# Rework of the HGRN2 head's score tree: diagonal and pair level through elementwise products and a ones matmul, the 16-token tail gathered in one matmul, levels regrouped

A Trainium2 kernel in Tile, reviewed for correctness before it was run.

## The reference

~~~python
import math
import jax, jax.numpy as jnp
from jax import lax
import numpy as np
D_MODEL = 2048
BATCH = 1
SEQ = 256
DEPTH = 2
N_META = 16
EXPAND = 2
MIX_WIDTH = EXPAND * D_MODEL
A_HEADS = 16
A_DK = 128
A_DV = 128
A_WIDTH = A_HEADS * A_DV
A_CHUNK = 64
B_HEADS = 16
B_KV_HEADS = 4
B_GROUP = B_HEADS // B_KV_HEADS
B_HEAD_DIM = 128
B_WIDTH = B_HEADS * B_HEAD_DIM
WINDOW = 128
C_HEAD_DIM = 128
C_HEADS = MIX_WIDTH // (2 * C_HEAD_DIM)
C_WIDTH = C_HEADS * 2 * C_HEAD_DIM
Q_BLOCK = 128
N_EVEN = (DEPTH + 1) // 2
N_ODD = DEPTH // 2
EVEN_SIZES = (A_HEADS * A_DK, A_HEADS * A_DK, A_HEADS * A_DK, A_WIDTH, A_WIDTH,
              B_WIDTH, B_KV_HEADS * B_HEAD_DIM, B_KV_HEADS * B_HEAD_DIM, B_WIDTH)
EVEN_IN = 3 * A_HEADS * A_DK + 2 * A_WIDTH + 2 * B_WIDTH + 2 * B_KV_HEADS * B_HEAD_DIM
ODD_IN = 4 * C_WIDTH
EPS = 1e-6
NEG = -1e30
kernel_name = "hybrid_hgrn2_swa_diffattn_encoder"
def rms_norm(t, g):
    tf = t.astype(jnp.float32)
    y = tf * lax.rsqrt(jnp.mean(tf * tf, axis=-1, keepdims=True) + EPS) * g.astype(jnp.float32)
    return y.astype(t.dtype)
def alibi_slopes(n):
    return jnp.exp2(-8.0 * jnp.arange(1, n + 1, dtype=jnp.float32) / n)
def split_cols(z, sizes):
    out, start = [], 0
    for s in sizes:
        out.append(z[..., start:start + s])
        start += s
    return out
def hgrn2_chunk_scan(q, logf, v):
    Bn, H, Lp, dk = q.shape
    dv = v.shape[-1]
    n = Lp // A_CHUNK
    k = -jnp.expm1(logf)
    def chunks(t):
        return t.reshape(Bn, H, n, A_CHUNK, t.shape[-1]).transpose(2, 0, 1, 3, 4)
    tril = jnp.tril(jnp.ones((A_CHUNK, A_CHUNK), dtype=bool))
    def step(S, blk):
        qc, lc, kc, vc = blk
        b = jnp.cumsum(lc, axis=2)
        o = jnp.einsum('bhtk,bhkv->bhtv', qc * jnp.exp(b), S)
        decay = jnp.exp(jnp.minimum(b[:, :, :, None, :] - b[:, :, None, :, :], 0.0))
        scores = jnp.einsum('bhtk,bhsk,bhtsk->bhts', qc, kc, decay)
        scores = jnp.where(tril, scores, 0.0)
        o = o + jnp.einsum('bhts,bhsv->bhtv', scores, vc)
        b_last = b[:, :, -1:, :]
        S = S * jnp.exp(b_last).transpose(0, 1, 3, 2)
        S = S + jnp.einsum('bhsk,bhsv->bhkv', kc * jnp.exp(b_last - b), vc)
        return S, o
    S0 = jnp.zeros((Bn, H, dk, dv), jnp.float32)
    _, o = lax.scan(step, S0, (chunks(q), chunks(logf), chunks(k), chunks(v)))
    return o.transpose(1, 2, 0, 3, 4).reshape(Bn, H, Lp, dv)
def hgrn2_bidir(q, zf, zb, v, lb):
    pad = (-N_META) % A_CHUNK
    lb = lb.astype(jnp.float32)
    def log_forget(z, lbd):
        lbd = lbd[None, :, None, :]
        return jnp.logaddexp(jnp.log(lbd), jnp.log1p(-lbd) + jax.nn.log_sigmoid(z.astype(jnp.float32)))
    def padt(t):
        return jnp.pad(t, ((0, 0), (0, 0), (pad, 0), (0, 0)))
    def flip(t):
        return jnp.flip(t, axis=2)
    qp, vp = padt(q), padt(v)
    lf, lbk = padt(log_forget(zf, lb[0])), padt(log_forget(zb, lb[1]))
    o_f = hgrn2_chunk_scan(qp, lf, vp)
    o_b = flip(hgrn2_chunk_scan(flip(qp), flip(lbk), flip(vp)))
    return (o_f + o_b)[:, :, pad:]
def window_attention(q, k, v, sink):
    Bn, Hk, G, L, d = q.shape
    nb = -(-L // WINDOW)
    Lq = nb * WINDOW
    scale = d ** -0.5
    slopes = alibi_slopes(B_HEADS).reshape(1, Hk, G, 1, 1, 1)
    qb = jnp.pad(q, ((0, 0), (0, 0), (0, 0), (0, Lq - L), (0, 0))).reshape(Bn, Hk, G, nb, WINDOW, d)
    def band(t):
        tp = jnp.pad(t, ((0, 0), (0, 0), (WINDOW, Lq - L + WINDOW), (0, 0)))
        tp = tp.reshape(Bn, Hk, nb + 2, WINDOW, t.shape[-1])
        return jnp.concatenate([tp[:, :, :-2], tp[:, :, 1:-1], tp[:, :, 2:]], axis=3)
    kw, vw = band(k), band(v)
    tq = jnp.arange(Lq).reshape(nb, WINDOW)
    ts = (jnp.arange(nb)[:, None] - 1) * WINDOW + jnp.arange(3 * WINDOW)[None, :]
    dist = jnp.abs(tq[:, :, None] - ts[:, None, :])
    valid = (dist <= WINDOW) & (ts[:, None, :] >= N_META) & (ts[:, None, :] < L)
    s_w = jnp.einsum('bhgnqd,bhnkd->bhgnqk', qb, kw).astype(jnp.float32) * scale - slopes * dist
    s_w = jnp.where(valid, s_w, NEG)
    dist_m = jnp.minimum(jnp.abs(tq[:, :, None] - jnp.arange(N_META)[None, None, :]), WINDOW)
    km, vm = k[:, :, :N_META], v[:, :, :N_META]
    s_m = jnp.einsum('bhgnqd,bhmd->bhgnqm', qb, km).astype(jnp.float32) * scale - slopes * dist_m
    s_sink = jnp.broadcast_to(sink.astype(jnp.float32).reshape(1, Hk, G, 1, 1, 1), s_m.shape[:-1] + (1,))
    p = jax.nn.softmax(jnp.concatenate([s_sink, s_m, s_w], axis=-1), axis=-1)
    p_m = p[..., 1:1 + N_META].astype(v.dtype)
    p_w = p[..., 1 + N_META:].astype(v.dtype)
    o = jnp.einsum('bhgnqm,bhmd->bhgnqd', p_m, vm) + jnp.einsum('bhgnqk,bhnkd->bhgnqd', p_w, vw)
    return o.reshape(Bn, Hk, G, Lq, d)[:, :, :, :L]
def diff_attention(q, k, v, lam):
    Bn, H, _, L, d = q.shape
    nb = -(-L // Q_BLOCK)
    Lq = nb * Q_BLOCK
    scale = d ** -0.5
    slopes = alibi_slopes(H).reshape(1, H, 1, 1, 1)
    qb = jnp.pad(q, ((0, 0), (0, 0), (0, 0), (0, Lq - L), (0, 0)))
    qb = qb.reshape(Bn, H, 2, nb, Q_BLOCK, d).transpose(3, 0, 1, 2, 4, 5)
    tq = jnp.arange(Lq).reshape(nb, Q_BLOCK)
    ts = jnp.arange(L)
    def block(args):
        qblk, tblk = args
        s = jnp.einsum('bhjqd,bhjkd->bhjqk', qblk, k).astype(jnp.float32) * scale
        s = s - slopes * jnp.abs(tblk[:, None] - ts[None, :])
        p = jax.nn.softmax(s, axis=-1)
        w = (p[:, :, 0] - lam * p[:, :, 1]).astype(v.dtype)
        return jnp.einsum('bhqk,bhkv->bhqv', w, v)
    o = lax.map(block, (qb, tq))
    return o.transpose(1, 2, 0, 3, 4).reshape(Bn, H, Lq, v.shape[-1])[:, :, :L]
def even_mixer(h, w_in, w_out, lb, a_norm, sink):
    Bn, L, _ = h.shape
    z = jnp.einsum('bld,de->ble', h, w_in)
    aq, afw, abw, ai, ag, bq, bk, bv, bg = split_cols(z, EVEN_SIZES)
    def heads(t, n):
        return t.reshape(Bn, L, n, -1).transpose(0, 2, 1, 3)
    a = hgrn2_bidir(heads(aq, A_HEADS), heads(afw, A_HEADS), heads(abw, A_HEADS), heads(ai, A_HEADS), lb)
    a = rms_norm(a, a_norm)
    a = a.transpose(0, 2, 1, 3).reshape(Bn, L, A_WIDTH).astype(h.dtype) * jax.nn.silu(ag)
    q = bq.reshape(Bn, L, B_KV_HEADS, B_GROUP, B_HEAD_DIM).transpose(0, 2, 3, 1, 4)
    o = window_attention(q, heads(bk, B_KV_HEADS), heads(bv, B_KV_HEADS), sink)
    o = o.transpose(0, 3, 1, 2, 4).reshape(Bn, L, B_WIDTH) * jax.nn.silu(bg)
    return jnp.einsum('ble,ed->bld', jnp.concatenate([a, o], axis=-1), w_out)
def odd_mixer(h, w_in, w_out, lam_vecs, c_norm, layer_idx):
    Bn, L, _ = h.shape
    z = jnp.einsum('bld,de->ble', h, w_in)
    cq, ck, cv, cg = split_cols(z, (C_WIDTH, C_WIDTH, C_WIDTH, C_WIDTH))
    q = cq.reshape(Bn, L, C_HEADS, 2, C_HEAD_DIM).transpose(0, 2, 3, 1, 4)
    k = ck.reshape(Bn, L, C_HEADS, 2, C_HEAD_DIM).transpose(0, 2, 3, 1, 4)
    v = cv.reshape(Bn, L, C_HEADS, 2 * C_HEAD_DIM).transpose(0, 2, 1, 3)
    lam_init = 0.8 - 0.6 * math.exp(-0.3 * layer_idx)
    lv = lam_vecs.astype(jnp.float32)
    lam = jnp.exp(jnp.sum(lv[0] * lv[1])) - jnp.exp(jnp.sum(lv[2] * lv[3])) + lam_init
    o = diff_attention(q, k, v, lam)
    o = rms_norm(o, c_norm) * (1.0 - lam_init)
    o = o.transpose(0, 2, 1, 3).reshape(Bn, L, C_WIDTH) * jax.nn.silu(cg)
    return jnp.einsum('ble,ed->bld', o, w_out)
def setup_inputs(seed: int = 0) -> dict:
    key = jax.random.key(seed)
    ks = jax.random.split(key, 16)
    f32 = jnp.float32
    nrm = lambda k, s: jax.random.normal(k, s, f32)
    return {
        "x": nrm(ks[0], (BATCH, SEQ, D_MODEL)),
        "meta_tokens": nrm(ks[1], (N_META, D_MODEL)),
        "norm_a": 1.0 + 0.02 * nrm(ks[2], (N_EVEN, D_MODEL)),
        "w_in_a": nrm(ks[3], (N_EVEN, D_MODEL, EVEN_IN)) * D_MODEL ** -0.5,
        "w_out_a": nrm(ks[4], (N_EVEN, MIX_WIDTH, D_MODEL)) * MIX_WIDTH ** -0.5,
        "hgrn_lb": nrm(ks[5], (2, N_EVEN, A_HEADS * A_DK)),
        "hgrn_norm": 1.0 + 0.02 * nrm(ks[6], (N_EVEN, A_DV)),
        "sink_logits": nrm(ks[7], (N_EVEN, B_HEADS)),
        "norm_c": 1.0 + 0.02 * nrm(ks[8], (N_ODD, D_MODEL)),
        "w_in_c": nrm(ks[9], (N_ODD, D_MODEL, ODD_IN)) * D_MODEL ** -0.5,
        "w_out_c": nrm(ks[10], (N_ODD, MIX_WIDTH, D_MODEL)) * MIX_WIDTH ** -0.5,
        "diff_lambda": 0.1 * nrm(ks[11], (N_ODD, 4, C_HEAD_DIM)),
        "diff_norm": 1.0 + 0.02 * nrm(ks[12], (N_ODD, 2 * C_HEAD_DIM)),
        "final_norm": 1.0 + 0.02 * nrm(ks[13], (D_MODEL,)),
    }
def reference(x, meta_tokens, norm_a, w_in_a, w_out_a, hgrn_lb, hgrn_norm, sink_logits,
              norm_c, w_in_c, w_out_c, diff_lambda, diff_norm, final_norm):
    Bn = x.shape[0]
    meta = jnp.broadcast_to(meta_tokens.astype(x.dtype)[None], (Bn, N_META, D_MODEL))
    h = jnp.concatenate([meta, x], axis=1)
    lbs = jnp.cumsum(jax.nn.softmax(hgrn_lb.astype(jnp.float32), axis=1), axis=1)
    lbs = lbs - lbs[:, :1]
    for layer in range(DEPTH):
        i = layer // 2
        if layer % 2 == 0:
            h = h + even_mixer(rms_norm(h, norm_a[i]), w_in_a[i], w_out_a[i],
                               lbs[:, i].reshape(2, A_HEADS, A_DK), hgrn_norm[i], sink_logits[i])
        else:
            h = h + odd_mixer(rms_norm(h, norm_c[i]), w_in_c[i], w_out_c[i],
                              diff_lambda[i], diff_norm[i], layer)
    return rms_norm(h, final_norm)[:, N_META:]
_drawn_inputs = setup_inputs
def setup_inputs(seed=0):
    import zlib
    import numpy as np
    out = dict(_drawn_inputs(seed))
    spreads = {}
    factors = {'hgrn_norm': 5.993,
     'sink_logits': 8.0,
     'norm_c': 4.314,
     'diff_norm': 8.0,
     'final_norm': 2.777}
    for name, (base, spread) in spreads.items():
        noise = np.random.default_rng([zlib.crc32(name.encode()), seed]).standard_normal(out[name].shape)
        drawn = base * np.exp(spread * noise) if base else spread * noise
        out[name] = __import__('jax').numpy.asarray(drawn.astype(out[name].dtype))
    for name, factor in factors.items():
        out[name] = (out[name] * factor).astype(out[name].dtype)
    return out
~~~

## The kernel before

This version passed the check below.

Parts that the change does not touch are left out, as marked.

~~~python
import math
from contextlib import ExitStack, nullcontext
import numpy as np
import concourse.bass as bass
from concourse import mybir
F32 = mybir.dt.float32
F32R = mybir.dt.float32r
U8 = mybir.dt.uint8
AF = mybir.ActivationFunctionType
ALU = mybir.AluOpType
AX = mybir.AxisListType
PSUM = bass.MemoryType.PSUM
P = 128
D = 2048
NM = 16
T = 256
L = NM + T
NJ = D // P
WIN = 128
HA = 16
HB = 16
KVB = 4
HC = 16
EPS = 1e-6
SCALE = 1.0 / math.sqrt(128.0)
RS = math.sqrt(128.0)
LAM_INIT = 0.8 - 0.6 * math.exp(-0.3)
BIG = -1e30
LEV = (1, 2, 4, 8, 16, 32, 64)
SLOPES = [float(np.exp2(np.float32(-8.0) * np.float32(i + 1) / np.float32(16))) for i in range(16)]
def even_tiles():
    out = []
    for h in range(HA):
        out += [("zf", h, 16 + h), ("zb", h, 32 + h), ("q", h, h), ("v", h, 48 + h), ("g", h, 64 + h)]
    for g in range(KVB):
        out += [("bk", g, 96 + g)]
        for u in range(4):
            out += [("bq", 4 * g + u, 80 + 4 * g + u)]
        out += [("bv", g, 100 + g)]
        for u in range(4):
            out += [("bg", 4 * g + u, 104 + 4 * g + u)]
    return out
def odd_tiles():
    out = []
    for h in range(HC):
        out += [("q", 2 * h, 2 * h), ("q", 2 * h + 1, 2 * h + 1)]
        out += [("k", 2 * h, 32 + 2 * h), ("k", 2 * h + 1, 33 + 2 * h)]
        out += [("v", 2 * h, 64 + 2 * h), ("v", 2 * h + 1, 65 + 2 * h)]
        out += [("g", 2 * h, 96 + 2 * h), ("g", 2 * h + 1, 97 + 2 * h)]
    return out
def constants():
    s = np.arange(P)
    t = np.arange(P)
    masks = np.zeros((P, len(LEV), P), np.float32)
    for i, m in enumerate(LEV):
        same = (s[:, None] // (2 * m)) == (t[None, :] // (2 * m))
        if m > 1:
            same &= (s[:, None] // m) != (t[None, :] // m)
        masks[:, i] = same
    sa = np.arange(L)
    def neg_b(tq):
        d = np.abs(tq[:, None] - sa[None, :]).astype(np.float32)
        r = np.where(d <= WIN, -d, np.float32(BIG))
        r[:, :NM] = -np.minimum(d[:, :NM], WIN)
        return r.astype(np.float32)
    c = np.zeros((P, 5 * L), np.float32)
    c[:, 0:L] = neg_b(np.arange(P))
    c[:, L : 2 * L] = neg_b(P + np.arange(P))
    c[:64, 2 * L : 3 * L] = neg_b(2 * P + np.tile(np.arange(NM), 4))
    for i in range(2):
        tq = NM + i * P + np.arange(P)
        c[:, (3 + i) * L : (4 + i) * L] = -np.abs(tq[:, None] - sa[None, :])
    ident = np.eye(P, dtype=np.float32)
    sl = np.zeros((P, KVB), np.float32)
    for g in range(KVB):
        for u in range(4):
            sl[u * NM : (u + 1) * NM, g] = np.float32(SLOPES[4 * g + u] * RS)
    cf = np.concatenate([c, ident, sl], axis=1)
    return masks, np.ascontiguousarray(cf)
NCF = 5 * L + P + KVB
def view(ap, off, dims):
    return bass.AP(tensor=ap.tensor, offset=ap.offset + off, ap=[list(ap.ap[0])] + [list(d) for d in dims])
class Trunk:
    def __init__(self, ctx, tc, ins, out):
        self.tc, self.nc, self.ins, self.out = tc, tc.nc, ins, out
        def pool(name, bufs, **kw):
            return ctx.enter_context(tc.tile_pool(name=name, bufs=bufs, **kw))
# ... lines 88 to 95 left out
        self.psum = {
            "pj": pool("pj", 3, space=PSUM),
            "sc": pool("sc", 2, space=PSUM),
            "tr": pool("tr", 2, space=PSUM),
            "o": pool("op", 1, space=PSUM),
# ... lines 101 to 108 left out
    def ps(self, which):
        return self.psum[which].tile([P, 512], F32, tag=which, name=self.nm("ps" + which))
    def one(self, tag, dims, dtype=F32):
        return self.w1.tile([P] + dims, dtype, tag=tag, name=self.nm(tag))
    def two(self, tag, dims, dtype=F32):
        return self.w2.tile([P] + dims, dtype, tag=tag, name=self.nm(tag))
    def setup(self):
        nc, ins, c = self.nc, self.ins, self.const
        self.exp_tables()
        vec = c.tile([P, 2 * NJ + 1 + 2 + 32 + 16 + 4], F32, tag="vec", name="vec")
        nc.scalar.dma_start(vec, ins["vec"])
        self.hT = self.big.tile([P, NJ, L], F32, tag="hT", name="hT")
        self.first = [self.wr.tile([P, 2048], F32, tag="wr", name=self.nm("wr")) for _ in range(2)]
        for q in range(4):
            s = slice(q * 512, q * 512 + 512)
            for u in range(2):
                nc.sync.dma_start(self.first[u][:, s], ins["w_in_a"][u][:, s])
                j = 4 * q + 2 * u
                nc.sync.dma_start(self.hT[:, j : j + 2, :], ins["hT"][:, j : j + 2, :])
        self.ga, self.gc = vec[:, 0:16], vec[:, 16:32]
        self.gn = vec[:, 32:33]
# ... lines 130 to 133 left out
        self.eps = c.tile([P, 1], F32, tag="eps", name="eps")
        nc.vector.memset(self.eps, EPS)
        vS = c.tile([P, 2 * P], F32R, tag="vS", name="vS")
        wS = c.tile([P, 512], F32R, tag="wS", name="wS")
        zero = self.one("X1", [512])
        nc.vector.memset(zero, 0.0)
        nc.vector.tensor_copy(vS, zero[:, : 2 * P])
        nc.vector.tensor_copy(wS, zero)
        self.vS, self.wS = vS[:80], wS[:80]
        ps = self.ps("tr")
        for _ in range(8):
            nc.tensor.matmul(ps, lhsT=vS[:, :P], rhs=wS, start=True, stop=True)
        self.onesr = c.tile([P, P], F32R, tag="onesr", name="onesr")
        self.kT = c.tile([P, P], F32, tag="kT", name="kT")
        nc.vector.memset(self.kT, 0.0)
        self.qT = c.tile([P, 3, NM], F32, tag="qT", name="qT")
        nc.vector.memset(zero, 1.0)
        nc.vector.tensor_copy(self.onesr, zero[:, :P])
    def setup_even(self):
        nc, ins, c = self.nc, self.ins, self.const
        cf = c.tile([P, NCF], F32, tag="cf", name="cf")
        mf = self.one("X3", [len(LEV), P])
        with self.tc.issue_after(self.loaded.ins):
            nc.sync.dma_start(cf, ins["cf"])
            nc.sync.dma_start(mf, ins["masks"])
        self.negB = [cf[:, 0:L], cf[:, L : 2 * L], cf[:64, 2 * L : 3 * L]]
        self.negC = [cf[:, 3 * L : 4 * L], cf[:, 4 * L : 5 * L]]
        self.ident = cf[:, 5 * L : 5 * L + P]
        self.slT = cf[:64, 5 * L + P :]
        self.masks = c.tile([P, len(LEV), P], U8, tag="masks", name="masks")
        nc.gpsimd.tensor_copy(self.masks, mf)
    def lower_bounds(self):
        nc, c = self.nc, self.const
        e, s = self.one("qt", [32]), self.one("qth", [32])
        nc.vector.tensor_tensor(e, self.lb0, self.lb0, op=ALU.subtract)
        nc.scalar.activation(e, e, AF.Exp)
        nc.vector.reciprocal(s, e)
        nc.vector.tensor_tensor(e, e, s, op=ALU.mult)
        self.lb = c.tile([P, 32], F32, tag="lb", name="lb")
        nc.vector.tensor_tensor(self.lb, e, e, op=ALU.subtract)
        self.lb1 = c.tile([P, 32], F32, tag="lb1", name="lb1")
        nc.vector.tensor_scalar(self.lb1, self.lb, -1.0, 1.0, op0=ALU.mult, op1=ALU.add)
    def setup_odd(self):
        nc, ins, c = self.nc, self.ins, self.const
        lv = self.one("X1", [512])
        nc.sync.dma_start(lv, ins["lamv"])
        pr = self.one("X7", [2, 128])
        lv4 = lv.rearrange("p (a b d) -> p a b d", a=2, b=2)
        nc.vector.tensor_tensor(pr, lv4[:, :, 0, :], lv4[:, :, 1, :], op=ALU.mult)
        ls = c.tile([P, 2], F32, tag="lsum", name="lsum")
        nc.vector.tensor_reduce(ls, pr, axis=AX.X, op=ALU.add)
        nc.scalar.activation(ls, ls, AF.Exp)
        self.nlam = c.tile([P, 1], F32, tag="nlam", name="nlam")
        nc.vector.tensor_tensor(self.nlam, ls[:, 1:2], ls[:, 0:1], op=ALU.subtract)
        nc.vector.tensor_scalar(self.nlam, self.nlam, -LAM_INIT, None, op0=ALU.add)
        self.dn = c.tile([P, 2], F32, tag="dn", name="dn")
        nc.vector.tensor_scalar(self.dn, self.dn0, 1.0 - LAM_INIT, None, op0=ALU.mult)
    def exp_tables(self):
        return self.tc.keep_in_program_order(self.nc.scalar.preload_act_table_set("natural_log_exp_and_others"))
    def prenorm(self, g, between=None):
        nc = self.nc
        self.hh = self.big.tile([P, NJ, L], F32R, tag="hh", name=self.nm("hh"))
        self.hl = self.big.tile([P, NJ, L], F32R, tag="hl", name=self.nm("hl"))
        for j in range(NJ):
            src = self.hT[:, j, :]
            last = nc.scalar.mul(self.hh[:, j, :], src, g[:, j : j + 1])
            nc.vector.scalar_tensor_tensor(
                self.hl[:, j, :], src, g[:, j : j + 1], self.hh[:, j, :].bitcast(F32), op0=ALU.mult, op1=ALU.subtract
            )
            if between:
                between(j)
        return last
    def stats(self, last):
        nc = self.nc
        part = self.one("X2", [4, L])
        for c in range(4):
            src = self.hT[:, 4 * c : 4 * c + 4, :]
            sq = part if c == 0 else self.one("X1", [4, L])
            if c < 2:
                nc.gpsimd.tensor_tensor(sq, src, src, op=ALU.mult)
            else:
                with self.tc.issue_after(last.ins):
                    nc.scalar.activation(sq, src, AF.Square)
            if c:
                (nc.vector if c == 3 else nc.gpsimd).tensor_tensor(part, part, sq, op=ALU.add)
        nc.vector.tensor_tensor(part[:, :2], part[:, :2], part[:, 2:], op=ALU.add)
        nc.vector.tensor_tensor(part[:, 0], part[:, 0], part[:, 1], op=ALU.add)
        ms = self.ps("tr")
        ones = self.one("u2_0", [P])
        nc.gpsimd.memset(ones, 1.0)
        nc.tensor.matmul(ms[:, :L], lhsT=ones, rhs=part[:, 0], start=True, stop=True)
        self.rstd = self.big.tile([P, L], F32, tag="rstd", name=self.nm("rstd"))
        nc.scalar.activation(self.rstd, ms[:, :L], AF.Ln, bias=self.eps, scale=1.0 / D)
        nc.scalar.activation(self.rstd, self.rstd, AF.Exp, scale=-0.5)
    def start(self, gen):
        self.gens.append(gen)
    def tick(self):
        for g in list(self.gens):
            if next(g, self) is self:
                self.gens.remove(g)
    def drain(self):
        while self.gens:
            self.tick()
    def product(self, *args, **kw):
        if self.products == 16:
            self.products = 0
            self.tick()
        self.nc.tensor.matmul(*args, **kw)
        self.products += 1
    def split(self, hi, lo, src, low=None):
        self.nc.scalar.copy(hi, src)
        (low or self.nc.vector).tensor_tensor(lo, src, hi.bitcast(F32), op=ALU.subtract)
    def parts(self):
        return [self.ws.tile([P, 1024], F32R, tag=t, name=self.nm(t)) for t in ("wh", "wl")]
# ... lines 248 to 251 left out
    def load(self, src, pieces=1):
        raw = self.wr.tile([P, 2048], F32, tag="wr", name=self.nm("wr"))
        n = 2048 // pieces
        for i in range(pieces):
            self.loaded = self.nc.sync.dma_start(raw[:, i * n : i * n + n], src[:, i * n : i * n + n])
        return raw
    def weights(self, src, pieces=1):
        raw = self.load(src, pieces)
        return [self.half(raw, 0), self.half(raw, 1)]
    def run(self, plan):
        srcs = [u for u in plan if isinstance(u, tuple)]
        ready = {}
        def prepare(i):
            if i < len(srcs) and i not in ready:
                ready[i] = self.weights(srcs[i][0], 1 if i else 2)
        i = 0
# ... lines 268 to 275 left out
    def three(self, ps, a, b, first, last):
        mm = self.nc.tensor.matmul
        mm(ps, lhsT=a[0], rhs=b[0], start=first, stop=False)
        mm(ps, lhsT=a[0], rhs=b[1], start=False, stop=False)
        return mm(ps, lhsT=a[1], rhs=b[0], start=False, stop=last)
    def eight(self, ps, w, bh, bl, first, last):
        t = [slice(k * P, k * P + P) for k in range(8)]
# ... lines 283 to 293 left out
    def scaled(self, dst, ps, lo_tok=0):
        self.nc.vector.tensor_tensor(dst, ps[:, : L - lo_tok], self.rstd[:, lo_tok:], op=ALU.mult)
        return dst
    def token_major(self, vT, v, col):
        yield
        self.to_tokens(vT, v, col)
    def to_tokens(self, vT, v, col):
        nc = self.nc
        ps = self.ps("tr")
        for i in range(3):
            r = P if i < 2 else NM
            nc.tensor.transpose(ps[:r, i * P : i * P + P], vT[:, i * P : i * P + r], self.ident)
        c = slice(col, col + P)
        self.split(v[:, 0, 0:2, c], v[:, 1, 0:2, c], ps[:, 0 : 2 * P].rearrange("p (a b) -> p a b", a=2))
        src = ps[:NM, 2 * P : 3 * P]
        nc.scalar.copy(self.vS[0:NM, c], src)
        nc.scalar.copy(self.vS[32 : 32 + NM, c], src)
        nc.vector.tensor_tensor(self.vS[64 : 64 + NM, c], src, self.vS[0:NM, c].bitcast(F32), op=ALU.subtract)
    def stack(self, src, w):
        nc = self.nc
        nc.scalar.copy(self.wS[0:NM, :w], src)
        nc.scalar.copy(self.wS[64 : 64 + NM, :w], src)
        nc.vector.tensor_tensor(self.wS[32 : 32 + NM, :w], src, self.wS[0:NM, :w].bitcast(F32), op=ALU.subtract)
    def rms(self, sqs, n, width):
        nc = self.nc
        ms = self.ps("tr")
        for i, sq in enumerate(sqs):
            nc.tensor.matmul(ms[:, :n], lhsT=self.onesr, rhs=sq, start=i == 0, stop=i == len(sqs) - 1)
        r = self.one("u2_1", [L])
        nc.scalar.activation(r[:, :n], ms[:, :n], AF.Ln, bias=self.eps, scale=1.0 / width)
        nc.scalar.activation(r[:, :n], r[:, :n], AF.Exp, scale=-0.5)
        return r
    def new_mix(self):
        return [self.mixp.tile([P, 8, L], F32R, tag=t, name=self.nm(t)) for t in ("mh", "ml")]
    def head_a(self, h, mix, slot):
        nc = self.nc
        s = {}
        def forget(d):
            def done(ps):
                self.start(gates(d, self.scaled(self.two("z", [L]), ps)))
            return done
        def gates(d, z):
            yield
            if d == 0:
                FK, KQ = self.one("X1", [2, 2, L]), self.one("X2", [2, 2, L])
                s["FK"], s["F"], s["K"], s["KX"], s["Q"] = FK, FK[:, 0], FK[:, 1], KQ[:, 0], KQ[:, 1]
            F, K, KX = s["F"], s["K"], s["KX"]
            nc.scalar.activation(F[:, d, :], z, AF.Exp, scale=-1.0)
            nc.scalar.activation(K[:, d, :], z, AF.Exp)
            both = s["FK"][:, :, d, :]
            nc.scalar.activation(both, both, AF.Ln, bias=1.0)
            nc.scalar.activation(both, both, AF.Exp, scale=-1.0)
            i = d * 16 + h
            lb, lb1 = self.lb[:, i : i + 1], self.lb1[:, i : i + 1]
            nc.gpsimd.tensor_scalar(F[:, d, :], F[:, d, :], lb1, lb, op0=ALU.mult, op1=ALU.add)
            nc.gpsimd.tensor_scalar(K[:, d, :], K[:, d, :], lb1, None, op0=ALU.mult)
            if d == 0:
                return
            H = L // 2
            for e in range(2):
                o = 1 - e
                nc.gpsimd.tensor_tensor(
                    view(KX, e * L + o, [[2, H]]), view(K, o, [[2, H]]), view(K, L + o, [[2, H]]), op=ALU.add
                )
            near = [[L + 1, 2], [2, H]]
            nc.vector.tensor_tensor(view(KX, 0, near), view(K, 0, near), view(F, 1, [[L - 1, 2], [2, H]]), op=ALU.mult)
        def query(ps):
            s["q"] = self.scaled(self.two("u0", [L]), ps)
            self.start(self.chain_a(s, mix, slot))
        def value(ps):
            s["v"] = self.one("X6", [2, 2, P], F32R)
            s["vT"] = self.scaled(self.two("t1", [L]), ps)
        def gate(ps):
            zg = self.scaled(self.two("zg", [L]), ps)
            g = s["gate"] = self.two("gate", [L])
            self.silu(g, zg, L)
            nc.gpsimd.tensor_scalar(g, g, self.gn, None, op0=ALU.mult)
        return [forget(0), forget(1), query, value, gate]
    def chain_a(self, s, mix, slot):
        nc = self.nc
        mm = nc.tensor.matmul
        F, K, KX, Q, q = s["F"], s["K"], s["KX"], s["Q"], s["q"]
        nc.vector.tensor_tensor(Q, view(F, L, [[-L, 2], [1, L]]), q.unsqueeze(1).broadcast_to([P, 2, L]), op=ALU.mult)
        yield
        MT = self.one("X3", [3, L])
        tail = self.ps("o")
        def keep(i, lp):
            dst = view(MT, 0, [[L + P, 2], [1, P]])
            src = lp[:, : 2 * P].rearrange("p (a b) -> p a b", a=2)
            nc.vector.copy_predicated(dst, self.masks[:, i, :].unsqueeze(1).broadcast_to([P, 2, P]), src)
        tots, ts = [F], [L]
        def update(m):
            n = (L if m <= 8 else T) // (2 * m)
            tt, w = tots[0], ts[0]
            qk = view(Q, 0, [[L + m, 2], [2 * m, n], [1, m]])
            nc.vector.tensor_tensor(qk, qk, view(tt, w + 1, [[-w - 1, 2], [2, n], [0, m]]), op=ALU.mult)
            if m > 1:
                qk = view(K, 0, [[L + m, 2], [2 * m, n], [1, m]])
                nc.vector.tensor_tensor(qk, qk, view(tt, 1, [[w - 1, 2], [2, n], [0, m]]), op=ALU.mult)
            nt = self.one("X7" if m == 1 else f"tot{m}", [2, n])
            nc.vector.tensor_tensor(nt, view(tt, 0, [[w, 2], [2, n]]), view(tt, 1, [[w, 2], [2, n]]), op=ALU.mult)
            tots[0], ts[0] = nt, n
        def operands(m):
            n = (L if m <= 8 else T) // (2 * m)
            w = n * 2 * m
            i = LEV.index(m)
            KS, QS = self.one(f"ks{i % 4}", [L]), self.one(f"u{i % 2}_{i // 2 % 2}", [L])
            for dst, src in ((KS, K), (QS, Q)):
                nc.scalar.copy(
                    dst[:, :w].rearrange("p (b d m) -> p b d m", d=2, m=m), view(src, 0, [[2 * m, n], [L + m, 2], [1, m]])
                )
            if m <= 4:
                nc.gpsimd.tensor_copy(self.kT[:, 32 * i + 32 : 32 * i + 32 + NM], KS[:, T:L])
                nc.gpsimd.tensor_copy(self.qT[:, i], QS[:, T:L])
            return KS, QS
        def level(m, lp, KS, QS):
            if m == 8:
                mm(tail[:NM, T + 3 * NM : T + 4 * NM], lhsT=KS[:, T:L], rhs=QS[:, T:L], start=True, stop=True)
            elif m == 16:
                mm(tail[:, T : T + 3 * NM], lhsT=self.kT, rhs=self.qT.rearrange("p a b -> p (a b)"), start=True, stop=True)
            for t in range(2):
                c = slice(t * P, t * P + P)
                last = mm(lp[:, c], lhsT=KS[:, c], rhs=QS[:, c], start=True, stop=True)
            return last
        near = [[L + 1, 2], [2, L // 2]]
        nc.gpsimd.tensor_copy(view(self.kT, 0, [[32, 2], [1, NM]]), KX[:, :, T:L])
        nc.gpsimd.tensor_copy(self.qT[:, 0], q[:, T:L])
        nc.gpsimd.tensor_copy(view(K, 0, near), view(KX, 0, near))
        update(1)
        pair = operands(2)
        yield
        lp = self.ps("sc")
        with self.tc.issue_after(level(2, lp[:, T:], *pair).ins):
            for d in range(2):
                o = 1 - d
                for t in range(2):
                    c = t * P + o
                    cols = [[2, P // 2]]
                    mm(view(lp, c, cols), lhsT=KX[:, d, t * P : t * P + P], rhs=view(q, c, cols), start=True, stop=True)
        keep(0, lp)
        keep(1, lp[:, T:])
        for m in (4, 16):
            update(m // 2)
            pair = operands(m)
            update(m)
            other = operands(2 * m)
            yield
            yield
            lp = self.ps("sc")
            with self.tc.issue_after(level(2 * m, lp[:, T:], *other).ins):
                level(m, lp, *pair)
                if m == 4:
                    self.to_tokens(s["vT"], s["v"], 0)
            keep(LEV.index(m), lp)
            keep(LEV.index(2 * m), lp[:, T:])
        update(32)
        pair = operands(64)
        update(64)
        tots = tots[0]
        QX, QT = self.one("u_2", [P]), self.two("gate", [NM])
        nc.vector.tensor_scalar(QX, Q[:, 0, :P], tots[:, 1, 1:2], None, op0=ALU.mult)
        nc.gpsimd.tensor_copy(QT, Q[:, 1, T:L])
        nc.vector.tensor_scalar(Q[:, 1, T:L], Q[:, 1, T:L], tots[:, 0, 1:2], None, op0=ALU.mult)
        yield
        yield
        lp = self.ps("sc")
        xp = self.ps("sc")
        W = P + NM
        with self.tc.issue_after(mm(xp[:, W + P : 2 * W], lhsT=K[:, 0, P:T], rhs=QT, start=True, stop=True).ins):
            level(64, lp, *pair)
        keep(6, lp)
        mm(xp[:, :W], lhsT=K[:, 0, :P], rhs=Q[:, 1, P:L], start=True, stop=True)
        mm(xp[:, W : W + P], lhsT=K[:, 1, P:T], rhs=Q[:, 0, :P], start=True, stop=True)
        mm(tail[:NM, :P], lhsT=K[:, 1, T:L], rhs=QX, start=True, stop=True)
        mm(tail[:NM, P:T], lhsT=K[:, 1, T:L], rhs=Q[:, 0, P:T], start=True, stop=True)
        nc.scalar.copy(MT[:, 0, P:L], xp[:, :W])
        nc.scalar.copy(MT[:, 1, :P], xp[:, W : W + P])
        nc.scalar.copy(MT[:, 1, T:L], xp[:, W + P : 2 * W])
        nc.scalar.copy(MT[:NM, 2, :T], tail[:NM, :T])
        for i, r, o, n in ((0, 0, 1, 2), (0, 32, 0, 2), (1, 64, 0, 1), (2, 96, 0, 1), (3, 0, 0, 1)):
            nc.vector.copy_predicated(
                MT[:NM, 2, T + o : L : n], self.masks[r : r + NM, i, r + o : r + NM : n], tail[r : r + NM, T + i * NM + o : T + (i + 1) * NM : n]
            )
        yield
        Mh, Ml = self.one("X4", [2, L], F32R), self.one("X5", [2, L], F32R)
        self.split(Mh, Ml, MT[:, :2])
        self.stack(MT[:NM, 2], L)
        yield
        v = s["v"]
        o = self.ps("o")
        for i in range(2):
            self.three(o[:, :L], (v[:, 0, i], v[:, 1, i]), (Mh[:, i], Ml[:, i]), i == 0, False)
        mm(o[:, :L], lhsT=self.vS[:, :P], rhs=self.wS[:, :L], start=False, stop=True)
        sq = self.two("sg", [L])
        nc.scalar.activation(sq, o[:, :L], AF.Square)
        sh, sl = self.one("u2_0", [L], F32R), self.one("u3_0", [L], F32R)
        self.split(sh, sl, sq, nc.gpsimd)
        yield
        r = self.rms([sh, sl], L, P)
        nc.gpsimd.tensor_tensor(r, r, s["gate"], op=ALU.mult)
        mx = self.one("u3_1", [L])
        nc.vector.tensor_tensor(mx, o[:, :L], r, op=ALU.mult)
        self.split(mix[0][:, slot, :], mix[1][:, slot, :], mx)
    def silu(self, dst, z, n):
        nc = self.nc
        g = self.two("sg", [n])
        nc.scalar.activation(g, z, AF.Exp, scale=-1.0)
        nc.scalar.activation(g, g, AF.Ln, bias=1.0)
        nc.scalar.activation(g, g, AF.Exp, scale=-1.0)
        nc.gpsimd.tensor_tensor(dst, g, z, op=ALU.mult)
    def group_b(self, g, mix, slot0):
        nc = self.nc
        s = {}
        def key(ps):
            s["k"] = k = self.one("X7", [2, L], F32R)
            self.split(k[:, 0], k[:, 1], self.scaled(self.two("z", [L]), ps))
        def value(ps):
            s["v"] = self.one("X6", [2, 2, P], F32R)
            self.start(self.token_major(self.scaled(self.two("t1", [L]), ps), s["v"], 0))
        def gate(u):
            def done(ps):
                if u == 0:
                    s["gB"] = self.one("X5", [4, L])
                self.silu(s["gB"][:, u, :], self.scaled(self.two("zg", [L]), ps), L)
                if u == 3:
                    self.start(self.chain_b(s, mix, slot0))
            return done
        def query(u):
            def done(ps):
                if u == 0:
                    s["qh"], s["ql"] = self.one("X1", [4, T], F32R), self.one("X2", [4, T], F32R)
                    s["qt"] = self.one("qt", [4, NM])
                    s["us"], s["mxs"] = {}, [self.one(f"mxs{b}", [4]) for b in range(3)]
                z = self.scaled(self.two("z", [L]), ps)
                self.split(s["qh"][:, u], s["ql"][:, u], z[:, :T])
                nc.gpsimd.tensor_copy(s["qt"][:, u], z[:, T:])
                self.start(self.scores_b(g, s, u))
                if u == 3:
                    self.start(self.softmax_b(g, s))
            return done
        return [key] + [query(u) for u in range(4)] + [value] + [gate(u) for u in range(4)]
    def score_b(self, g, s, blk, u, lhs):
        nc, k = self.nc, s["k"]
        rows, n = (P, T) if blk == 0 else (P, L) if blk == 1 else (64, L)
        ps = self.ps("sc")
        self.three(ps[:rows, :n], lhs, (k[:, 0, :n], k[:, 1, :n]), True, True)
        ub = self.two("gate", [L])
        slope = SLOPES[4 * g + u] * RS if blk < 2 else self.slT[:, g : g + 1]
        nc.gpsimd.tensor_scalar(ub[:rows, :n], self.negB[blk][:, :n], slope, None, op0=ALU.mult)
        t = self.one(f"u{u}_{blk}" if blk < 2 else "u_2", [L])
        nc.vector.tensor_tensor_reduce(
            t[:rows, :n], ps[:rows, :n], ub[:rows, :n], scale=SCALE, scalar=-3e38,
            op0=ALU.add, op1=ALU.max, accum_out=s["mxs"][blk][:rows, u : u + 1],
        )
        s["us"][blk, u] = t
    def scores_b(self, g, s, u):
        yield
        for blk in range(2):
            c = slice(blk * P, blk * P + P)
            self.score_b(g, s, blk, u, (s["qh"][:, u, c], s["ql"][:, u, c]))
            if blk == 0:
                yield
    def softmax_b(self, g, s):
        nc, sm, us = self.nc, self.sm, s["us"]
        qth, qtl = self.one("qth", [4, NM], F32R), self.one("qtl", [4, NM], F32R)
        self.split(qth, qtl, s["qt"])
        yield
        yield
        self.score_b(g, s, 2, 0, (qth.rearrange("p a b -> p (a b)"), qtl.rearrange("p a b -> p (a b)")))
        for blk in range(3):
# ... lines 564 to 567 left out
            nm_, es, dd = (sm.tile([P, 4], F32, tag=t, name=self.nm(t)) for t in ("nmx", "es", "dd"))
            nc.vector.tensor_tensor(mx[rw, un], mx[rw, un], sk[rw, un], op=ALU.max)
            nc.vector.tensor_scalar(nm_[rw, un], mx[rw, un], -1.0, None, op0=ALU.mult)
            nc.vector.tensor_tensor(es[rw, un], sk[rw, un], mx[rw, un], op=ALU.subtract)
            nc.scalar.activation(es[rw, un], es[rw, un], AF.Exp)
            for u in range(units):
                t = us[blk, u]
                nc.scalar.activation(t[rw, :n], t[rw, :n], AF.Exp, bias=nm_[rw, u : u + 1], accum_out=dd[rw, u : u + 1])
            nc.vector.tensor_tensor(dd[rw, un], dd[rw, un], es[rw, un], op=ALU.add)
            nc.vector.reciprocal(dd[rw, un], dd[rw, un])
            for u in range(units):
                t = us[blk, u]
                nc.vector.tensor_scalar(t[rw, :n], t[rw, :n], dd[rw, u : u + 1], None, op0=ALU.mult)
            yield
    def chain_b(self, s, mix, slot0):
        nc, us, gB, v = self.nc, s["us"], s["gB"], s["v"]
        for blk in range(3):
            rows, n, units = ((P, T, 4), (P, L, 4), (64, L, 1))[blk]
            rw = slice(0, rows)
            Ph, Pl = self.one("X3", [2, 512], F32R), self.one("X4", [2, 512], F32R)
            ni = 2 if blk == 0 else 3
            w = units * rows
            for i in range(ni):
                r = P if i < 2 else NM
                tp = self.ps("tr")
                for u in range(units):
                    nc.tensor.transpose(tp[:r, u * P : u * P + rows], us[blk, u][rw, i * P : i * P + r], self.ident[rw, rw])
                if i < 2:
                    self.split(Ph[:, i, :w], Pl[:, i, :w], tp[:, :w])
                else:
                    self.stack(tp[:r, :w], w)
                if i == 0:
                    yield
            yield
            o = self.ps("o")
            for i in range(2):
                self.three(o[:, :w], (v[:, 0, i], v[:, 1, i]), (Ph[:, i, :w], Pl[:, i, :w]), i == 0, i == ni - 1)
            if ni == 3:
                nc.tensor.matmul(o[:, :w], lhsT=self.vS[:, :P], rhs=self.wS[:, :w], start=False, stop=True)
            rows = P if blk < 2 else NM
            gb = gB[:, :, blk * P : blk * P + rows]
# ... lines 609 to 611 left out
    def out_unit(self, w, key, u, lo=0):
        n = L - lo
        def products(ws):
            mix = self.mix[key]
            for e in range(2):
                ps = self.ps("pj")
                self.eight(ps[:, :n], ws[e], mix[0][:, :, :n], mix[1][:, :, :n], True, True)
                d = self.hT[:, u * 2 + e, lo:]
                self.nc.vector.tensor_tensor(d, d, ps[:, :n], op=ALU.add)
        return w[key[1] * 8 + u], products
    def in_units(self, w, base, begin, lows):
# ... lines 623 to 627 left out
    def first_units(self, g, done):
        ps = [self.ps("sc") for _ in range(2)]
        ws = [[self.parts() for _ in range(2)] for _ in range(2)]
        def quarter(u, q):
# ... lines 632 to 634 left out
        def between(j):
            q = j // 4
            if j % 4 == 1:
                quarter(1, q)
            elif j % 4 == 3:
                for k in range(4 * q, 4 * q + 4):
                    for u in range(2):
# ... lines 642 to 658 left out
    def even(self):
        w_in, w_out = self.ins["w_in_a"], self.ins["w_out_a"]
        def head(h):
            if h % 8 == 0:
# ... lines 663 to 682 left out
    def head_c(self, h, mix, slot):
        nc = self.nc
        s = {"g": None}
        def query(j):
            def done(ps):
                if j == 0:
                    s["q"] = self.one("X1", [2, 2, T], F32R)
                q = s["q"]
                self.split(q[:, j, 0], q[:, j, 1], self.scaled(self.two("z", [T]), ps, NM), nc.gpsimd)
            return done
        def key(j):
            def done(ps):
                if j == 0:
                    s["k"] = self.one("X2", [2, 2, L], F32R)
                k = s["k"]
                self.split(k[:, j, 0], k[:, j, 1], self.scaled(self.two("z", [L]), ps), nc.gpsimd)
                if j == 1:
                    self.start(self.scores_c(h, s))
            return done
        def value(j):
            def done(ps):
                if j == 0:
                    s["v"] = self.one("X4", [2, 2, 2 * P], F32R)
                s["vT", j] = self.scaled(self.two("t1", [L]), ps)
                if j == 1:
                    for i in range(2):
                        self.start(self.token_major(s["vT", i], s["v"], i * P))
            return done
        def gate(j):
            def done(ps):
                if j == 0:
                    s["g"] = self.one("gC", [2, T])
                self.silu(s["g"][:, j], self.scaled(self.two("zg", [T]), ps, NM), T)
                nc.gpsimd.tensor_scalar(s["g"][:, j], s["g"][:, j], self.dn[:, j : j + 1], None, op0=ALU.mult)
                if j == 1:
                    self.start(self.chain_c(s, mix, slot))
            return done
        return [f(j) for f in (query, key, value, gate) for j in range(2)]
    def scores_c(self, h, s):
        nc, sm, q, k = self.nc, self.sm, s["q"], s["k"]
# ... lines 723 to 727 left out
        for i in range(2):
            mxs, dd = (sm.tile([P, 2], F32, tag=t, name=self.nm(t)) for t in ("nmx", "dd"))
# ... lines 730 to 792 left out
    def final(self):
        nc, w, mix = self.nc, self.ins["w_out_c"], self.mix[1, 3]
        fb = self.big.tile([P, D], F32, tag="hl", name="fnorm")
        nc.sync.dma_start(fb, self.ins["fnorm"].broadcast_to([P, D]))
        ht = self.big.tile([P, 2, D], F32, tag="hh", name="ht")
        ms = self.const.tile([P, 2, 5], F32, tag="fms", name="fms")
        rs = self.const.tile([P, 2], F32, tag="frs", name="frs")
        for c in range(4):
            for t in range(2):
# ... lines 802 to 805 left out
                nc.scalar.copy(ht[:, t, c * 512 : c * 512 + 512], ps)
        def part(ps, t, k, hi, lo, cols=slice(0, 512)):
            ts = slice(t * P, t * P + P)
            for i in range(2):
# ... lines 810 to 812 left out
            return last
        def add(ps, t, c, cols=slice(0, 512), i=0):
            x = ht[:, t, c * 512 + cols.start : c * 512 + cols.stop]
            nc.vector.tensor_tensor(x, x, ps[:, cols], op=ALU.add)
# ... lines 817 to 820 left out
        for c in range(4):
# ... lines 822 to 831 left out
            for t in range(2):
# ... lines 833 to 844 left out
                for i, queue in enumerate((nc.sync, nc.scalar, nc.sync, nc.scalar)):
# ... lines 846 to 853 left out
                    queue.dma_start(self.out[t * P : t * P + P, n], x)
def trunk_kernel(tc, ins, out):
    with ExitStack() as ctx:
        k = Trunk(ctx, tc, ins, out)
# ... lines 858 to 861 left out
def layout(inputs):
# ... lines 863 to 876 left out
    cols = [
# ... lines 878 to 882 left out
        np.tile(f["sink_logits"][0][None, :], (P, 1)),
        np.tile(np.repeat(f["sink_logits"][0].reshape(KVB, 4).T, NM, axis=0), (2, 1)),
    ]
    a["lamv"] = np.tile(f["diff_lambda"][0].reshape(1, 512), (P, 1))
# ... lines 887 to 890 left out
def kernel(**inputs):
# ... lines 892 to 896 left out
    for name, a in layout(inputs).items():
        arrays[f"in_{name}_dram"] = a
        aps[name] = nc.dram_tensor(f"in_{name}_dram", a.shape, mybir.dt.from_np(a.dtype), kind="ExternalInput").ap()
    out = nc.dram_tensor("out_0_dram", (T, D), F32, kind="ExternalOutput").ap()
# ... lines 901 to 905 left out
~~~

## The change

The change shortens the chain that builds the transposed score matrix of each HGRN2 head. The diagonal and neighbour-pair scores become elementwise products of key and query, summed over the key dimension by a matmul against a constant block of ones and picked out by masks, with the diagonal given its own mask. The remaining levels are paired as 2/4, 8/16 and 32/64. All score pieces with keys in the last 16 tokens, apart from the diagonal and pair level, come from a single matmul of `kT` with a widened `qT`, issued late so that the "o" bank is held only briefly.

~~~diff
--- before.py
+++ after.py
@@ -26,8 +26,9 @@
 RS = math.sqrt(128.0)
 LAM_INIT = 0.8 - 0.6 * math.exp(-0.3)
 BIG = -1e30
 LEV = (1, 2, 4, 8, 16, 32, 64)
+DIAG = len(LEV)
 SLOPES = [float(np.exp2(np.float32(-8.0) * np.float32(i + 1) / np.float32(16))) for i in range(16)]
 def even_tiles():
     out = []
     for h in range(HA):
@@ -50,14 +51,12 @@
     return out
 def constants():
     s = np.arange(P)
     t = np.arange(P)
-    masks = np.zeros((P, len(LEV), P), np.float32)
+    masks = np.zeros((P, DIAG + 1, P), np.float32)
     for i, m in enumerate(LEV):
-        same = (s[:, None] // (2 * m)) == (t[None, :] // (2 * m))
-        if m > 1:
-            same &= (s[:, None] // m) != (t[None, :] // m)
-        masks[:, i] = same
+        masks[:, i] = ((s[:, None] // (2 * m)) == (t[None, :] // (2 * m))) & ((s[:, None] // m) != (t[None, :] // m))
+    masks[:, DIAG] = s[:, None] == t[None, :]
     sa = np.arange(L)
     def neg_b(tq):
         d = np.abs(tq[:, None] - sa[None, :]).astype(np.float32)
         r = np.where(d <= WIN, -d, np.float32(BIG))
@@ -145,23 +144,24 @@
             nc.tensor.matmul(ps, lhsT=vS[:, :P], rhs=wS, start=True, stop=True)
         self.onesr = c.tile([P, P], F32R, tag="onesr", name="onesr")
         self.kT = c.tile([P, P], F32, tag="kT", name="kT")
         nc.vector.memset(self.kT, 0.0)
-        self.qT = c.tile([P, 3, NM], F32, tag="qT", name="qT")
-        nc.vector.memset(zero, 1.0)
-        nc.vector.tensor_copy(self.onesr, zero[:, :P])
+        self.qT = c.tile([P, 3 * NM + T], F32, tag="qT", name="qT")
+        self.ones = c.tile([P, P], F32, tag="ones", name="ones")
+        nc.vector.memset(self.ones, 1.0)
+        nc.vector.tensor_copy(self.onesr, self.ones)
     def setup_even(self):
         nc, ins, c = self.nc, self.ins, self.const
         cf = c.tile([P, NCF], F32, tag="cf", name="cf")
-        mf = self.one("X3", [len(LEV), P])
+        mf = self.one("X3", [DIAG + 1, P])
         with self.tc.issue_after(self.loaded.ins):
             nc.sync.dma_start(cf, ins["cf"])
             nc.sync.dma_start(mf, ins["masks"])
         self.negB = [cf[:, 0:L], cf[:, L : 2 * L], cf[:64, 2 * L : 3 * L]]
         self.negC = [cf[:, 3 * L : 4 * L], cf[:, 4 * L : 5 * L]]
         self.ident = cf[:, 5 * L : 5 * L + P]
         self.slT = cf[:64, 5 * L + P :]
-        self.masks = c.tile([P, len(LEV), P], U8, tag="masks", name="masks")
+        self.masks = c.tile([P, DIAG + 1, P], U8, tag="masks", name="masks")
         nc.gpsimd.tensor_copy(self.masks, mf)
     def lower_bounds(self):
         nc, c = self.nc, self.const
         e, s = self.one("qt", [32]), self.one("qth", [32])
@@ -218,11 +218,9 @@
                 (nc.vector if c == 3 else nc.gpsimd).tensor_tensor(part, part, sq, op=ALU.add)
         nc.vector.tensor_tensor(part[:, :2], part[:, :2], part[:, 2:], op=ALU.add)
         nc.vector.tensor_tensor(part[:, 0], part[:, 0], part[:, 1], op=ALU.add)
         ms = self.ps("tr")
-        ones = self.one("u2_0", [P])
-        nc.gpsimd.memset(ones, 1.0)
-        nc.tensor.matmul(ms[:, :L], lhsT=ones, rhs=part[:, 0], start=True, stop=True)
+        nc.tensor.matmul(ms[:, :L], lhsT=self.ones, rhs=part[:, 0], start=True, stop=True)
         self.rstd = self.big.tile([P, L], F32, tag="rstd", name=self.nm("rstd"))
         nc.scalar.activation(self.rstd, ms[:, :L], AF.Ln, bias=self.eps, scale=1.0 / D)
         nc.scalar.activation(self.rstd, self.rstd, AF.Exp, scale=-0.5)
     def start(self, gen):
@@ -349,15 +347,13 @@
             nc.gpsimd.tensor_scalar(K[:, d, :], K[:, d, :], lb1, None, op0=ALU.mult)
             if d == 0:
                 return
             H = L // 2
-            for e in range(2):
-                o = 1 - e
-                nc.gpsimd.tensor_tensor(
-                    view(KX, e * L + o, [[2, H]]), view(K, o, [[2, H]]), view(K, L + o, [[2, H]]), op=ALU.add
-                )
-            near = [[L + 1, 2], [2, H]]
-            nc.vector.tensor_tensor(view(KX, 0, near), view(K, 0, near), view(F, 1, [[L - 1, 2], [2, H]]), op=ALU.mult)
+            nc.gpsimd.tensor_tensor(KX[:, 0], K[:, 0], K[:, 1], op=ALU.add)
+            nc.vector.tensor_tensor(
+                view(KX, L + 1, [[-1, 2], [2, H]]), view(K, 0, [[L + 1, 2], [2, H]]), view(F, 1, [[L - 1, 2], [2, H]]), op=ALU.mult
+            )
+            nc.gpsimd.tensor_copy(view(K, 0, [[L + 1, 2], [2, H]]), view(KX, L + 1, [[-1, 2], [2, H]]))
         def query(ps):
             s["q"] = self.scaled(self.two("u0", [L]), ps)
             self.start(self.chain_a(s, mix, slot))
         def value(ps):
@@ -375,13 +371,14 @@
         F, K, KX, Q, q = s["F"], s["K"], s["KX"], s["Q"], s["q"]
         nc.vector.tensor_tensor(Q, view(F, L, [[-L, 2], [1, L]]), q.unsqueeze(1).broadcast_to([P, 2, L]), op=ALU.mult)
         yield
         MT = self.one("X3", [3, L])
-        tail = self.ps("o")
         def keep(i, lp):
             dst = view(MT, 0, [[L + P, 2], [1, P]])
-            src = lp[:, : 2 * P].rearrange("p (a b) -> p a b", a=2)
+            src = lp[:, :T].rearrange("p (a b) -> p a b", a=2)
             nc.vector.copy_predicated(dst, self.masks[:, i, :].unsqueeze(1).broadcast_to([P, 2, P]), src)
+        def keep_last(i, src):
+            nc.vector.copy_predicated(MT[:NM, 2, T:L], self.masks[:NM, i, :NM], src)
         tots, ts = [F], [L]
         def update(m):
             n = (L if m <= 8 else T) // (2 * m)
             tt, w = tots[0], ts[0]
@@ -401,80 +398,73 @@
             for dst, src in ((KS, K), (QS, Q)):
                 nc.scalar.copy(
                     dst[:, :w].rearrange("p (b d m) -> p b d m", d=2, m=m), view(src, 0, [[2 * m, n], [L + m, 2], [1, m]])
                 )
-            if m <= 4:
-                nc.gpsimd.tensor_copy(self.kT[:, 32 * i + 32 : 32 * i + 32 + NM], KS[:, T:L])
-                nc.gpsimd.tensor_copy(self.qT[:, i], QS[:, T:L])
+            if m <= 8:
+                nc.gpsimd.tensor_copy(self.kT[:, 32 * i - 32 : 32 * i - 32 + NM], KS[:, T:L])
+                nc.gpsimd.tensor_copy(self.qT[:, i * NM - NM : i * NM], QS[:, T:L])
             return KS, QS
-        def level(m, lp, KS, QS):
-            if m == 8:
-                mm(tail[:NM, T + 3 * NM : T + 4 * NM], lhsT=KS[:, T:L], rhs=QS[:, T:L], start=True, stop=True)
-            elif m == 16:
-                mm(tail[:, T : T + 3 * NM], lhsT=self.kT, rhs=self.qT.rearrange("p a b -> p (a b)"), start=True, stop=True)
+        def level(lp, KS, QS):
             for t in range(2):
                 c = slice(t * P, t * P + P)
                 last = mm(lp[:, c], lhsT=KS[:, c], rhs=QS[:, c], start=True, stop=True)
             return last
-        near = [[L + 1, 2], [2, L // 2]]
-        nc.gpsimd.tensor_copy(view(self.kT, 0, [[32, 2], [1, NM]]), KX[:, :, T:L])
-        nc.gpsimd.tensor_copy(self.qT[:, 0], q[:, T:L])
-        nc.gpsimd.tensor_copy(view(K, 0, near), view(KX, 0, near))
+        nc.gpsimd.tensor_tensor(KX, KX, q.unsqueeze(1).broadcast_to([P, 2, L]), op=ALU.mult)
         update(1)
         pair = operands(2)
-        yield
-        lp = self.ps("sc")
-        with self.tc.issue_after(level(2, lp[:, T:], *pair).ins):
-            for d in range(2):
-                o = 1 - d
-                for t in range(2):
-                    c = t * P + o
-                    cols = [[2, P // 2]]
-                    mm(view(lp, c, cols), lhsT=KX[:, d, t * P : t * P + P], rhs=view(q, c, cols), start=True, stop=True)
-        keep(0, lp)
-        keep(1, lp[:, T:])
-        for m in (4, 16):
-            update(m // 2)
-            pair = operands(m)
-            update(m)
-            other = operands(2 * m)
-            yield
-            yield
+        update(2)
+        other = operands(4)
+        yield
+        for i, r in ((DIAG, 0), (0, 1)):
             lp = self.ps("sc")
-            with self.tc.issue_after(level(2 * m, lp[:, T:], *other).ins):
-                level(m, lp, *pair)
-                if m == 4:
-                    self.to_tokens(s["vT"], s["v"], 0)
-            keep(LEV.index(m), lp)
-            keep(LEV.index(2 * m), lp[:, T:])
-        update(32)
-        pair = operands(64)
+            mm(lp[:, :L], lhsT=self.ones, rhs=KX[:, r], start=True, stop=True)
+            keep(i, lp)
+            keep_last(i, lp[:NM, T:L])
+        yield
+        for m in (2, 8, 32):
+            if m > 2:
+                update(m // 2)
+                pair = operands(m)
+                update(m)
+                other = operands(2 * m)
+                yield
+                yield
+            if m < 32:
+                lp = self.ps("sc")
+                with self.tc.issue_after(level(lp[:, T:], *other).ins):
+                    level(lp, *pair)
+                    if m == 2:
+                        self.to_tokens(s["vT"], s["v"], 0)
+                keep(LEV.index(m), lp)
+                keep(LEV.index(2 * m), lp[:, T:])
         update(64)
         tots = tots[0]
-        QX, QT = self.one("u_2", [P]), self.two("gate", [NM])
-        nc.vector.tensor_scalar(QX, Q[:, 0, :P], tots[:, 1, 1:2], None, op0=ALU.mult)
+        QT = self.two("gate", [NM])
+        nc.vector.tensor_scalar(self.qT[:, 3 * NM + P :], Q[:, 0, :P], tots[:, 1, 1:2], None, op0=ALU.mult)
         nc.gpsimd.tensor_copy(QT, Q[:, 1, T:L])
         nc.vector.tensor_scalar(Q[:, 1, T:L], Q[:, 1, T:L], tots[:, 0, 1:2], None, op0=ALU.mult)
-        yield
+        nc.gpsimd.tensor_copy(self.kT[:, 96 : 96 + NM], K[:, 1, T:L])
+        nc.gpsimd.tensor_copy(self.qT[:, 3 * NM : 3 * NM + P], Q[:, 0, P:T])
         yield
         lp = self.ps("sc")
+        level(lp, *pair)
+        level(lp[:, T:], *other)
+        keep(5, lp)
+        keep(6, lp[:, T:])
         xp = self.ps("sc")
+        tail = self.ps("o")
         W = P + NM
-        with self.tc.issue_after(mm(xp[:, W + P : 2 * W], lhsT=K[:, 0, P:T], rhs=QT, start=True, stop=True).ins):
-            level(64, lp, *pair)
-        keep(6, lp)
+        mm(tail[:, : 3 * NM + T], lhsT=self.kT, rhs=self.qT, start=True, stop=True)
+        mm(xp[:, W + P : 2 * W], lhsT=K[:, 0, P:T], rhs=QT, start=True, stop=True)
         mm(xp[:, :W], lhsT=K[:, 0, :P], rhs=Q[:, 1, P:L], start=True, stop=True)
         mm(xp[:, W : W + P], lhsT=K[:, 1, P:T], rhs=Q[:, 0, :P], start=True, stop=True)
-        mm(tail[:NM, :P], lhsT=K[:, 1, T:L], rhs=QX, start=True, stop=True)
-        mm(tail[:NM, P:T], lhsT=K[:, 1, T:L], rhs=Q[:, 0, P:T], start=True, stop=True)
         nc.scalar.copy(MT[:, 0, P:L], xp[:, :W])
         nc.scalar.copy(MT[:, 1, :P], xp[:, W : W + P])
         nc.scalar.copy(MT[:, 1, T:L], xp[:, W + P : 2 * W])
-        nc.scalar.copy(MT[:NM, 2, :T], tail[:NM, :T])
-        for i, r, o, n in ((0, 0, 1, 2), (0, 32, 0, 2), (1, 64, 0, 1), (2, 96, 0, 1), (3, 0, 0, 1)):
-            nc.vector.copy_predicated(
-                MT[:NM, 2, T + o : L : n], self.masks[r : r + NM, i, r + o : r + NM : n], tail[r : r + NM, T + i * NM + o : T + (i + 1) * NM : n]
-            )
+        nc.scalar.copy(MT[:NM, 2, P:T], tail[96 : 96 + NM, 3 * NM : 3 * NM + P])
+        nc.scalar.copy(MT[:NM, 2, :P], tail[96 : 96 + NM, 3 * NM + P :][:, :P])
+        for i in range(3):
+            keep_last(i + 1, tail[32 * i : 32 * i + NM, i * NM : i * NM + NM])
         yield
         Mh, Ml = self.one("X4", [2, L], F32R), self.one("X5", [2, L], F32R)
         self.split(Mh, Ml, MT[:, :2])
         self.stack(MT[:NM, 2], L)
~~~

## The check

The check is the build for the chip, then a run in the instruction-level simulator with its race detector on. The run must end, and the outputs must be finite and agree with the reference within bounds. The ways it can end:

A. it passes
B. a data race: two accesses to the same memory (SBUF, PSUM or DRAM) that nothing orders, a PSUM bank conflict among them
C. a semaphore race: a wait that different increments can meet, or an increment or clear that is not ordered with a wait and can change what the wait sees
D. deadlock or hang: instructions wait on each other for ever, whether the build finds the cycle, the simulator stops, or the run times out
E. NaN or inf turns up in an output or on the way
F. wrong values: finite, but they differ from the reference by more than the check allows
G. a read of memory that was never written or still holds another tile's data, or an access out of bounds
H. the build refuses the kernel: no space, an operand or instruction that the hardware rules do not allow, or a check of the builder such as low-precision accumulation
I. the chip stops the program with an error

## The review, before the run

**Diagonal and pair algebra.** `KX[:, 0]` becomes K0+K1, the diagonal key.
- The vector write through `view(KX, L + 1, [[-1, 2], [2, H]])` puts K0[2i]·F0[2i+1] at KX[1][2i+1], and K1[2i+1]·F1[2i] at KX[1][2i].
- After the multiply by `q`, column t of `KX[:, 1]` sums to the score of t against its partner.
- The ones matmul repeats that sum on every row. Mask `DIAG` keeps s=t and mask 0 keeps the partner.
- The copy back sets K0[even] and K1[odd] to the values the old `near` copy gave. It precedes the in-place multiply of KX, and Tile orders the two through KX.

**Coverage of MT (uninitialised reads).** The masks for m=1..64 now all exclude the same half, and with `DIAG` they partition the 128×128 block. In the 16×16 tail, `DIAG` and masks 0 to 3 cover every element. `MT[:, 0, P:L]`, `MT[:, 1, :P]` and `MT[:, 1, T:L]` come from `xp`. `MT[:NM, 2, :T]` comes from two scalar copies. Nothing read by `split` or `stack` is left unwritten.

**Tail matmul.** `qT` has 3·16+256 = 304 columns, within one 512-column bank.
- Levels 2, 4 and 8 have i = 1, 2, 3. They fill kT columns 0, 32, 64 and qT columns 0, 16, 32.
- K[1][T:L] goes to kT column 96, after `update(8)` has finished with it.
- Queries P:T occupy qT columns 48:176, and the scaled queries 0:P occupy 176:304. The reads at rows 96:112 use those ranges.
- `keep_last(i + 1, tail[32 * i ...])` pairs rows 0, 32, 64 with masks 1, 2, 3.
- `kT` is zeroed in setup, and all of `qT` is written before the first read.

**Level order.** The `update`/`operands` sequence is still 1, 2, 4, …, 64. Tags `ks1`/`u1_0` (m=2, then 32) and `ks2`/`u0_1` (m=4, then 64) are rewritten only after the level-2/4 matmuls have been traced. KS for m≥16 holds 256 columns and `level` reads exactly those.

**Generator timing.** The chain still takes 12 steps and its last K/Q read is still in step 9. The next head's `FK` and `KQ` are made about two ticks later, so X1 and X2 do not cross. `to_tokens` moves from step 5 to step 4. If a unit issues 48 products, as the visible structure suggests, it gives three ticks, so step 4 falls in the gate unit, after `value` has set `s["vT"]`. The margin is one tick smaller but sufficient.

**PSUM.** "sc" has two banks. Each step-3 tile is consumed by its own keeps, and step 9 needs only `lp` and `xp`. `tail` takes the single "o" bank in step 9 and is drained before `o` is written. That is a shorter hold than before. Every new matmul is a lone start/stop group, so cleared written-bits cannot spoil a sum.

**Operand rules.** The mask now starts at partition 0 while the PSUM source starts at 32 or 64. The Trainium skill's VectorE page applies the start-partition restriction to SBUF inputs, and here only the mask is in SBUF. The scalar copies from partition 96 to 0 move 16 rows within one quadrant. Negative outer steps were already used on inputs; one now appears on an output, with distinct in-range elements L..2L-1.

**Space.** The const pool grows by about 1.7 KB per partition: `qT` +1024, `ones` +512, `masks` +128. `mf` becomes 4096 bytes, equal to the existing X3 maximum from `Ph`. With the pool sizes not shown, a rough total suggests several KB remain.

**Setup.** `self.ones` is written in `setup`, before `stats` uses it, and `onesr` is copied from it. The host mask array and both mask tiles grow together to eight planes.

**Numerics.** The same products are summed in fp32, and the unused cross terms of the tail matmul are finite.

Least trusted: the SBUF budget, and the negative-step output view.

A 80%, B 3%, C 1%, D 4%, E 1%, F 3%, G 2%, H 5%, I 1%.
Forecast: A.

## The result

The version passed the check. It also gave the right result on a Trainium2 chip.

## Which parts matter

Each of these was run through the same check:

- the change without its part at lines 222 to 359 (from `ones = self.one("u2_0", [P])`) of the kernel before: gave wrong values ("output 0 (1, 256, 2048): relative error 1.300e+00 (under 2e-2 is asked for); farthest at (0, 180, 1776): 6.258129596710205 for -11.671104431152344")

## Why

The version passed the check and gave the right result on a Trainium2 chip. The lines show why at the places below. The one part-run covers only the `stats` and `gates` part.

**KX layout and its readers.** The old `gates` put the neighbour product at `KX[0][even]` and `KX[1][odd]`, and K0+K1 in the other slots. The new chain needs row 0 to be all K0+K1.
- In row 1, slot 2i+1 must hold K0[2i]·F0[2i+1].
- In row 1, slot 2i must hold K1[2i+1]·F1[2i].
- `view(KX, L + 1, [[-1, 2], [2, H]])` writes exactly that, so `KX[:, 1]` times `q` pairs each product with its own query.

The run without the part at lines 222 to 359 kept the old `gates` under the new chain. It gave "relative error 1.300e+00" against 2e-2.

By reading, three things go wrong in that mix:
- Even diagonal slots hold a neighbour product.
- Odd pair slots meet the wrong query, and even pair slots hold K0+K1.
- The fold back into K is missing, since `nc.gpsimd.tensor_copy(view(K, 0, near), ...)` is gone from the chain.

The run does not separate these. It also reverts the `ones` tile in `stats`, which by reading only supplies the same constant.

**Fold before the in-place product.** The copy from KX to K stands at the end of `gates`. `nc.gpsimd.tensor_tensor(KX, KX, q...)` comes later in the chain on the same tile, so Tile's tracking orders them. Swapping them in code would put `q` into K (not run).

**Masks.** For s≠t the highest differing bit selects exactly one level, and `DIAG` takes s=t. The old level-1 mask included the diagonal. Keeping it would let `keep(0, lp)` overwrite the diagonal with a neighbour score (not run). In the 16×16 tail, `DIAG` and levels 1, 2, 4 and 8 cover every element, so, with the plain copies, no cell of MT that is read later is left unwritten.

**Tail matmul.** `kT` has column groups at 0, 32, 64 and 96. `qT` has 48 level columns, then 128 for queries P:T, then 128 for queries 0:P: 304 in all, inside one 512-column bank. The readers use `tail[96 : 96 + NM, ...]` and `tail[32 * i : 32 * i + NM, i * NM : ...]`, which match the writers. An offset wrong by one group could give finite wrong scores (not run).

`kT` and `qT` are single tiles shared by all heads and now read only in step 9. A next chain entering step 2 before that would overwrite parts of them in code order. The chain takes 12 steps. At 48 products per unit a head spans 15 ticks, so consecutive chains do not overlap.

**`to_tokens` one step earlier.** It now runs in step 4. Three ticks fall in the value unit, so the fourth comes after `s["vT"]` is set. At that count no tick is spare: one step earlier would look up a missing key (not run). The count leans on lines left out, but the pass agrees with it.

**PSUM.** Every new matmul is its own start/stop group, so clearing written-bits loses no partial sum. `tail` is taken and drained in step 9, before `o` takes the same "o" slot in step 11.

**Not settled.** How much SBUF is spare, how near the error came to its bound, and whether the rework is faster.

## On a chip

The version is reported right on a Trainium2 chip, so the open question of whether silicon accepts `copy_predicated` with a mask at partition 0 and a PSUM source at 32 or 64 is answered for this kernel. The simulator pass alone would have left that to the Trainium skill's "VectorE: DVE Perf Modes", which gives the compiler's start-partition comparison for SBUF inputs only. Nothing shown speaks of speed or of repeated runs.

## The review in hindsight

The forecast was right. The deciding step was following the product K0[2i]·F0[2i+1] from its writer to slot 2i+1 of `KX[:, 1]` and on to the query it meets. The part-run confirms that this layout and its readers must change together.

Three places are weaker than they read. "move 16 rows within one quadrant" is wrong as written: the rows go from partitions 96:112, the fourth quadrant, to 0:16, the first. The source rows lie in one quadrant and the destination rows in another. The old code already made scalar copies from partition 0 to 32 in `to_tokens` and from 0 to 64 in `stack`, which would have been the better support.

"a rough total suggests several KB remain" rests on no printed pool sizes; the pass shows only that the kernel fits.

The generator paragraph checked X1 and X2 but did not name the shared `kT` and `qT`, whose read moved from the level-16 step to step 9. The same step count closes that place, but it deserved its own line.

## What to carry to other kernels

When a buffer's layout changes, trace each element from its new writer to every reader, including copies back into other buffers; here the new reader over the old layout ran to the end and gave finite wrong values. When masked writes are meant to fill a tile, show that the masks partition it. When work moves between steps of interleaved generators, recount the steps for every shared tile and for every value another callback must have set.
